# A change to a kernel

A Trainium2 kernel in Tile for eight cores. Each change is traced through the code before it is run; then its result is given, and at the end why.

## The inputs

From the reference program:

~~~python
D_MODEL = 1024
BATCH = 1
SEQ = 1024
DEPTH = 2
MEM_LEN = 256
EPS = 1e-6
Q_BLOCK = 128
A_HEADS = 8
A_QK_DIM = 64
A_V_DIM = 2 * A_QK_DIM
A_WIDTH = A_HEADS * A_V_DIM
B_WIDTH = D_MODEL // 2
CONV_W = 3
C_HEADS = 12
C_DIM = 128
C_WIDTH = C_HEADS * C_DIM
X_HEADS = 4
X_DIM = 128
X_WIDTH = X_HEADS * X_DIM
EVEN_MIX = A_WIDTH + B_WIDTH + X_WIDTH
ODD_MIX = C_WIDTH + X_WIDTH
EVEN_IN = 4 * A_WIDTH + 4 * B_WIDTH + 2 * X_WIDTH
ODD_IN = 4 * C_WIDTH + C_HEADS + 2 * X_WIDTH
kernel_name = "hybrid_diffattn_shortconv_fox_memxattn"
_drawn_inputs = setup_float32
def setup_float32(seed: int = 0) -> dict:
    key = jax.random.key(0)
    ks = jax.random.split(key, 32)
    it = iter(range(32))
    ne = (DEPTH + 1) // 2
    no = DEPTH // 2
    def nrm(shape, scale):
        return scale * jax.random.normal(ks[next(it)], shape, jnp.float32)
    def gain(shape):
        return 1.0 + 0.02 * jax.random.normal(ks[next(it)], shape, jnp.float32)
    return {
        "x": nrm((BATCH, SEQ, D_MODEL), 1.0),
        "mem": nrm((BATCH, MEM_LEN, D_MODEL), 1.0),
        "e_norm_g": gain((ne, D_MODEL)),
        "e_w_in": nrm((ne, D_MODEL, EVEN_IN), D_MODEL ** -0.5),
        "e_w_out": nrm((ne, EVEN_MIX, D_MODEL), EVEN_MIX ** -0.5),
        "e_a_q_norm_g": gain((ne, A_QK_DIM)),
        "e_a_k_norm_g": gain((ne, A_QK_DIM)),
        "e_a_lambda": nrm((ne, 4, A_QK_DIM), 0.1),
        "e_a_out_norm_g": gain((ne, A_V_DIM)),
        "e_b_conv_w": nrm((ne, CONV_W, B_WIDTH), CONV_W ** -0.5),
        "e_b_conv_b": nrm((ne, B_WIDTH), 0.02),
        "e_x_q_norm_g": gain((ne, X_DIM)),
        "e_x_k_norm_g": gain((ne, X_DIM)),
        "e_mem_norm_g": gain((ne, D_MODEL)),
        "e_w_mem_kv": nrm((ne, D_MODEL, 2 * X_WIDTH), D_MODEL ** -0.5),
        "o_norm_g": gain((no, D_MODEL)),
        "o_w_in": nrm((no, D_MODEL, ODD_IN), D_MODEL ** -0.5),
        "o_w_out": nrm((no, ODD_MIX, D_MODEL), ODD_MIX ** -0.5),
        "o_c_q_norm_g": gain((no, C_DIM)),
        "o_c_k_norm_g": gain((no, C_DIM)),
        "o_c_forget_b": 3.0 + nrm((no, C_HEADS), 0.5),
        "o_x_q_norm_g": gain((no, X_DIM)),
        "o_x_k_norm_g": gain((no, X_DIM)),
        "o_mem_norm_g": gain((no, D_MODEL)),
        "o_w_mem_kv": nrm((no, D_MODEL, 2 * X_WIDTH), D_MODEL ** -0.5),
    }
def setup_float32(seed=0):
    import zlib
    import numpy as np
    out = dict(_drawn_inputs(seed))
    spreads = {}
    factors = {'e_norm_g': 3.353,
     'e_a_q_norm_g': 8.0,
     'e_a_k_norm_g': 8.0,
     'e_a_out_norm_g': 8.0,
     'e_b_conv_b': 8.0,
     'e_x_q_norm_g': 8.0,
     'e_x_k_norm_g': 8.0,
     'e_mem_norm_g': 8.0,
     'o_norm_g': 8.0,
     'o_c_q_norm_g': 8.0,
     'o_c_k_norm_g': 8.0,
     'o_x_q_norm_g': 8.0,
     'o_x_k_norm_g': 8.0,
     'o_mem_norm_g': 8.0}
    for name, (base, spread) in spreads.items():
        noise = np.random.default_rng([zlib.crc32(name.encode()), seed]).standard_normal(out[name].shape)
        drawn = base * np.exp(spread * noise) if base else spread * noise
        out[name] = __import__('jax').numpy.asarray(drawn.astype(out[name].dtype))
    for name, factor in factors.items():
        out[name] = (out[name] * factor).astype(out[name].dtype)
    return out
def setup_inputs():
    return {k: jnp.asarray(v).astype(jnp.bfloat16) for k, v in setup_float32(0).items()}
~~~

## The kernel

This version passes the check below. Parts that the changes do not touch are left out, as marked.

~~~python
import contextlib
import math
import concourse.bass as bass
from concourse import mybir
F32 = mybir.dt.float32
F16 = mybir.dt.float16
BF16 = mybir.dt.bfloat16
ALU = mybir.AluOpType
ACT = mybir.ActivationFunctionType
AX = mybir.AxisListType
GROUPS = [list(range(8))]
EPS = 1e-6
BIG = 1.0e30
def bc(ap, axis, n):
    a = ap.unsqueeze(axis)
    shape = list(a.shape)
    shape[axis] = n
# ... lines 18 to 24 stand in the diff
        while tasks and tasks[0][0] <= tick:
            active.append(tasks.pop(0)[1])
# ... lines 27 to 37 stand in the diff
        active = alive
        tick += 1
def kernel(tc, ins, outs):
    nc = tc.nc
    out = outs[0]
    pid_s = nc.sync.partition_id()
    pid_v = nc.vector.partition_id()
    pid_p = nc.tensor.partition_id()
    par_v, pair_v = pid_v % 2, pid_v // 2
    par_s, pair_s = pid_s % 2, pid_s // 2
    par_p = pid_p % 2
    v, s, g, pe = nc.vector, nc.scalar, nc.gpsimd, nc.tensor
    x, mem = ins["x"], ins["mem"]
    with contextlib.ExitStack() as st:
        cp = st.enter_context(tc.sbuf_pool(name="cp", bufs=1))
# ... lines 53 to 63 stand in the diff
            return pT.tile([128, 1024 if dt != F32 else 512], dt, name="tps")
        def colload(dst, src, off, k0=0, k1=8):
            nc.sync.dma_start(out=dst, in_=src[128 * k0:128 * k1, bass.ds(off, 128)].rearrange("(k p) c -> p k c", p=128))
        xt, memt = [None] * 8, [None] * 2
        W0c = wp.tile([128, 8, 1024], F16, name="W0c", tag="W0c")
        W0 = W0c[:, :, 0:512]
        Wc = W0c[:, :, 512:1024].rearrange("p k (b c) -> p k b c", b=4)
        Wx = wp.tile([128, 8, 256], F16, name="Wx", tag="Wx")
        Wm = [wp.tile([128, 8, 256], F16, name="Wm0", tag="Wm"), None]
        WO0 = wp.tile([128, 16, 1024], BF16, name="WO0", tag="WO")
        xs = wp.tile([128, 1024], BF16, name="xs")
        XT = wp.tile([128, 6, 1024], BF16, name="XT", tag="W1")
        W1_ = [None]
        n_x = [0]
        W1s = wp.tile([128, 8, 512], BF16, name="W1s")
        Wf = wp.tile([128, 8, 12], BF16, name="Wf")
        wi0, wi1 = ins["e_w_in"][0], ins["o_w_in"][0]
# ... lines 81 to 83 left out
        def loadx(t):
            xt[t] = xtile(f"xt{t}")
            nc.sync.dma_start(out=xt[t], in_=x[0, 128 * t:128 * (t + 1), :])
        prow = cp.tile([64, 128], BF16, name="prow")
        prows = {}
        def row(name, src, r, n=1):
# ... lines 90 to 105 left out
        small.append(lambda: nc.sync.dma_start(out=prow[40:43, :], in_=ins["e_b_conv_w"][0][:, bass.ds(pair_s * 128, 128)]))
        small.append(lambda: nc.sync.dma_start(out=prow[43:44, :], in_=ins["e_b_conv_b"][0:1, bass.ds(pair_s * 128, 128)]))
        gout = cp.tile([128, 128], BF16, name="gout")
        lamr = cp.tile([128, 256], BF16, name="lamr")
        fb = cp.tile([128, 12], BF16, name="fb")
        small.append(lambda: nc.sync.dma_start(out=gout[:], in_=ins["e_a_out_norm_g"][0].partition_broadcast(128)))
        small.append(lambda: nc.sync.dma_start(out=lamr[:], in_=ins["e_a_lambda"][0].rearrange("a d -> (a d)").partition_broadcast(128)))
        small.append(lambda: nc.sync.dma_start(out=fb[:], in_=ins["o_c_forget_b"][0].partition_broadcast(128)))
        def some(n):
            for _ in range(n):
                if small:
                    small.pop(0)()
        v.memset(prow[:], 0.0)
# ... lines 119 to 127 stand in the diff
        for t in range(2):
            memt[t] = xtile(f"memt{t}")
            nc.sync.dma_start(out=memt[t], in_=mem[0, 128 * t:128 * (t + 1), :])
            some(3)
        loadx(3)
        for b in range(2):
            colload(Wm[0][:, :, 128 * b:128 * (b + 1)].bitcast(BF16), ins["e_w_mem_kv"][0], pair_s * 128 + 512 * b)
        some(99)
        def loader():
            loadx(4)
            for b in range(2):
                colload(Wx[:, :, 128 * b:128 * (b + 1)].bitcast(BF16), wi0, pair_s * 128 + 6144 + 512 * b)
# ... lines 140 to 142 left out
            for b in (1, 0, 2, 3):
                colload(Wc[:, :, b, :].bitcast(BF16), wi0, pair_s * 128 + 4096 + 512 * b)
# ... lines 145 to 161 left out
        def load_W1(src):
            nc_off = [hA, hA + 1536, hB + 1536, hA + 3072, hB + 3072, hA + 4608]
            W1 = W1_[0] = wp.tile([128, 8, 768], BF16, name="W1", tag="W1")
            gate(Wf[0:1, 0, 0:1], src)
            nc.sync.dma_start(out=Wf[:], in_=wi1[:, 6144:6156].rearrange("(k p) c -> p k c", p=128))
            for i, off in enumerate(nc_off):
                gate(W1[0:1, 0, 128 * i:128 * i + 1], src)
                colload(W1[:, :, 128 * i:128 * (i + 1)], wi1, off)
        def load_W1s(src):
            for i, off in enumerate([hB, pair_s * 128 + 6156, hB + 4608, pair_s * 128 + 6668]):
                gate(W1s[0:1, 0, 128 * i:128 * i + 1], src)
                colload(W1s[:, :, 128 * i:128 * (i + 1)], wi1, off)
            Wm[1] = wp.tile([128, 8, 256], F16, name="Wm1", tag="Wm")
            for b in range(2):
                d = Wm[1][:, :, 128 * b:128 * (b + 1)].bitcast(BF16)
                gate(d[0:1, 0, 0:1], src)
                colload(d, ins["o_w_mem_kv"][0], pair_s * 128 + 512 * b)
        ones16 = cp.tile([128, 128], F16, name="ones16")
        g.memset(ones16[:], 1.0)
        id16 = cp.tile([128, 128], F16, name="id16")
        g.affine_select(out=id16[:], in_=ones16[:], compare_op=ALU.is_equal, fill=0.0, base=0,
                        pattern=[[-1, 128]], channel_multiplier=1)
        idb = cp.tile([128, 128], BF16, name="idb")
        g.tensor_copy(out=idb[:], in_=id16[:])
        nhalf = cp.tile([128, 8], F32, name="nhalf")
        g.memset(nhalf[:], -0.5)
        def rstd(dst, src, n):
# ... lines 189 to 207 stand in the diff
        cmask = cp.tile([128, 128], BF16, name="cmask")
        g.affine_select(out=cmask[:], in_=zb[:, 0:128], compare_op=ALU.is_ge, fill=BIG, base=0,
                        pattern=[[-1, 128]], channel_multiplier=1)
        sl8 = cp.tile([128, 8], F32, name="sl8")
        for h in range(8):
            v.memset(sl8[:, h:h + 1], 2.0 ** (-(h + 1)))
        slope = cp.tile([128, 1], F32, name="slope")
        v.tensor_copy(out=slope[:], in_=sl8[:, bass.ds(pid_v, 1)])
        AL = wp.tile([128, 1024], F32, name="AL", tag="AL")
        g.iota(AL[:], pattern=[[1, 1024]], base=0, channel_multiplier=0, allow_small_or_imprecise_dtypes=True)
        v.tensor_scalar(out=AL[:], in0=AL[:], scalar1=slope[:], scalar2=-1.0, op0=ALU.mult, op1=ALU.mult)
# ... lines 219 to 223 left out
        P = {}
        pcol = cp.tile([128, 64], F32, name="pcol")
        ge, gme, gmo, go = (pcol[:, 8 * i_:8 * i_ + 8] for i_ in range(4))
        def pcols(a, b):
            tp = tps(BF16)
            if a == 0:
                pe.transpose(tp[:, 0:8], grow[:], idb[0:8, 0:8])
            else:
                pe.transpose(tp[:, 0:64], prow[:], idb[0:64, 0:64])
            v.tensor_copy(out=pcol[:, a:b], in_=tp[:, a:b])
# ... lines 234 to 240 left out
        def params1():
# ... lines 242 to 251 left out
            nlam = cp.tile([128, 1], F32, name="nlam")
# ... lines 253 to 255 left out
        def params2():
            P["gX0"] = prod("gX0", "exq", "exk", 128 ** -0.5)
            P["gC1"] = prod("gC1", "ocq", "ock", -(128 ** -0.5))
            P["gX1"] = prod("gX1", "oxq", "oxk", 128 ** -0.5)
            P["cwf"], P["cbf"] = pcol[:, 40:43], pcol[:, 43:44]
            xsT = wp.tile([128, 8, 128], BF16, name="xsT")
            P["xsT"] = xsT
        def resid():
            tp = tps(BF16)
            for k in range(8):
                pe.transpose(tp[:, 128 * k:128 * (k + 1)], xs[:, 128 * k:128 * (k + 1)], idb[:])
            v.tensor_copy(out=P["xsT"][:], in_=tp[:].rearrange("p (k q) -> p k q", k=8))
        def consts1():
            smask2 = cp.tile([128, 2, 256], BF16, name="smask2")
# ... lines 270 to 272 left out
            smask = cp.tile([128, 256], BF16, name="smask")
            v.tensor_copy(out=smask[:], in_=smask2[:, bass.ds(par_v, 1), :].rearrange("p a b -> p (a b)"))
            onesb = cp.tile([128, 8], BF16, name="onesb")
            g.memset(onesb[:], 1.0)
            idf = cp.tile([64, 64], F32, name="idf")
            g.tensor_copy(out=idf[:], in_=id16[0:64, 0:64])
            P["onesb"], P["idf"] = onesb, idf
            onesf = cp.tile([128, 128], F32, name="onesf")
            g.memset(onesf[:], 1.0)
            tri = cp.tile([128, 128], F32, name="tri")
# ... lines 283 to 310 stand in the diff
            for t in range(2):
# ... lines 312 to 323 stand in the diff
            yield
            tp = tps()
            for t in range(2):
                pe.transpose(tp[:, 128 * t:128 * (t + 1)], kn[:, t, :], id16[:])
            v.tensor_copy(out=mkT[l][:], in_=tp[:, 0:256])
        def silu2(src, n, name, bufs=2, scale=0.5):
            th = w2.tile([128, n], F32, name="th" + name, bufs=bufs)
            s.activation(out=th[:], in_=src, func=ACT.Tanh, scale=scale)
            z = w3.tile([128, n], F32, name="z" + name, bufs=1 if name == "c" else 3 if name in "dx" else 2)
            v.scalar_tensor_tensor(out=z[:], in0=th[:], scalar=1.0, in1=src, op0=ALU.add, op1=ALU.mult)
            return z
        def exp_rows(ps, n, nm, name, w, sign=-1.0):
            Pt = w2.tile([128, w], F16, name="P" + name)
            l = w3.tile([128, 1], F32, name="l" + name)
            s.activation(out=Pt[:, 0:n], in_=ps, func=ACT.Exp, bias=nm[:], scale=sign, accum_out=l[:])
            rl = w3.tile([128, 1], F32, name="rl" + name)
            v.reciprocal(out=rl[:], in_=l[:])
            return Pt, rl
        def rowmax(ps, name):
            nm = w3.tile([128, 1], F32, name="nm" + name)
            v.tensor_reduce(out=nm[:], in_=ps, axis=AX.X, op=ALU.max, negate=True)
            return nm
        def biasmax(ps, bias, name):
            nm = w3.tile([128, 1], F32, name="nm" + name)
# ... lines 348 to 356 left out
        def pv_finish(Pt, rl, nblk, vfn, gz, dst, on_act):
            tp = tps()
# ... lines 359 to 361 left out
            if on_act:
                s.copy(out=PT[:, 0:128 * nblk], in_=tp[:, 0:128 * nblk])
            else:
                v.tensor_copy(out=PT[:, 0:128 * nblk], in_=tp[:, 0:128 * nblk])
            yield
            o = tps(F32)
            for kb in range(nblk):
                pe.matmul(o[:, 0:128], lhsT=PT[:, 128 * kb:128 * (kb + 1)], rhs=vfn(kb), start=(kb == 0), stop=(kb == nblk - 1))
            y = w3.tile([128, 128], F16, name="y")
            v.scalar_tensor_tensor(out=y[:], in0=o[:, 0:128], scalar=rl[:], in1=gz, op0=ALU.mult, op1=ALU.mult)
            yield
            y_out(y, dst)
        def y_out(y, dst):
            tp2 = tps()
            pe.transpose(tp2[:, 0:128], y[:], id16[:])
            v.tensor_copy(out=dst, in_=tp2[:, 0:128].rearrange("p (c r) -> p c r", c=4))
        ys = [[wp.tile([128, 8, 128], F16, name=f"ys{l}{h}", tag=f"ys{h}") for h in range(2)] for l in range(2)]
        h1 = [wp.tile([128, 8, 64], F32, name=f"h1{h}") for h in range(2)]
        def xattn(l, i, qT, gz):
            ps = prj()
            pe.matmul(ps[:, 0:256], lhsT=qT, rhs=mkT[l][:], start=True, stop=True)
            nm = rowmax(ps[:, 0:256], "x")
            Pt, rl = exp_rows(ps[:, 0:256], 256, nm, "x", 256, sign=1.0)
            yield
            a = i % 2
# ... lines 387 to 408 stand in the diff
            for k in range(8):
                pe.matmul(ps[:], lhsT=uT[h][:, k, c0:c0 + 128], rhs=W0[:, k, :], start=(k == 0), stop=(k == 7))
# ... lines 411 to 417 stand in the diff
            gz = w3.tile([128, 128], F32, name="gzd", bufs=4)
            g.tensor_tensor(out=gz[:], in0=z[:], in1=P["goutf"][:], op=ALU.mult)
            yield
            qn = w2.tile([128, 4, 64], F16, name="qn")
            v.tensor_tensor(out=qn[:], in0=qk, in1=bc(qss[:], 2, 64), op=ALU.mult)
            yield
            tp = tps()
            qf = qn[:].rearrange("p a d -> p (a d)")
            for b in range(2):
                pe.transpose(tp[:, 128 * b:128 * (b + 1)], qf[:, 128 * b:128 * (b + 1)], id16[:])
            Qs = [Q0[j][t % 3] for j in range(2)]
            v.tensor_copy(out=K0[:, 128 * t:128 * (t + 1)], in_=tp[:, 128:256])
            for j in range(2):
                r0 = 64 * j
                v.tensor_scalar(out=Qs[j][r0:r0 + 64, :], in0=tp[r0:r0 + 64, 0:128], scalar1=P["gA0"][r0:r0 + 64, :], scalar2=None, op0=ALU.mult)
            yield
# ... lines 434 to 440 stand in the diff
                pe.matmul(S[:, 128 * t:n], lhsT=idb[:], rhs=cmask[:], start=False, stop=True)
                nm = biasmax(S[:, 0:n], AL[:, 0:n], f"d{j}")
                Ps.append(exp_rows(S[:, 0:n], n, nm, f"d{j}", 1024))
# ... lines 444 to 450 stand in the diff
            AT = w2.tile([128, 1024], F16, name="PT", bufs=2)
            for q0 in range(0, t + 1, 4):
                q1 = min(t + 1, q0 + 4)
                ap = tps(F32)
                for kb in range(q0, q1):
                    for j in range(2):
                        pe.matmul(ap[:, 128 * (kb - q0):128 * (kb - q0 + 1)], lhsT=Ps[j][0][:, 128 * kb:128 * (kb + 1)], rhs=D[j][:],
                                  start=(j == 0), stop=(j == 1))
                s.copy(out=AT[:, 128 * q0:128 * q1], in_=ap[:, 0:128 * (q1 - q0)])
            yield
            o = prj()
            for kb in range(t + 1):
                pe.matmul(o[:, 0:128], lhsT=AT[:, 128 * kb:128 * (kb + 1)], rhs=QKVZ[kb][:, 256:384], start=(kb == 0), stop=(kb == t))
            jk = w2.tile([128, 1024], BF16, name="osq", tag="junk", bufs=1)
            oss = w3.tile([128, 1], F32, name="oss")
            s.activation(out=jk[:, 0:128], in_=o[:, 0:128], func=ACT.Square, accum_out=oss[:])
            og = w3.tile([128, 128], F32, name="og", bufs=2)
            v.tensor_tensor(out=og[:], in0=o[:, 0:128], in1=gz[:], op=ALU.mult)
# ... lines 469 to 475 stand in the diff
        def x0(i):
            h, a = i // 2, i % 2
# ... lines 478 to 490 stand in the diff
            rstd(qss[:], qss[:], 128)
            z = silu2(A[:, 128:256], 128, "x")
            yield
            qn = w2.tile([128, 128], F16, name="xn")
            v.tensor_scalar(out=qn[:], in0=A[:, 0:128], scalar1=qss[:], scalar2=None, op0=ALU.mult)
            yield
            tp = tps()
            pe.transpose(tp[:, 0:128], qn[:], id16[:])
            xqT = w2.tile([128, 128], F16, name="xqT")
            s.activation(out=xqT[:], in_=tp[:, 0:128], func=ACT.Copy, scale=P["gX0"][:])
            yield
            yield from xattn(0, i, xqT[:], z[:])
# ... lines 503 to 509 stand in the diff
                ps = prj()
                for a in range(2):
                    for k in range(8):
# ... lines 513 to 536 stand in the diff
            with tc.collective(replica_groups=GROUPS, shared_outs=[dst], sems=1) as cc:
                (recv,) = cc.sems
                inc = cc.remote_dma_broadcast_einops(dst, src, remote_sem=recv, rearrange="R p S f -> S p R f")
                cc.wait_inc(recv, inc, acquire=[dst])
        def allg(src, dst, pat):
            with tc.collective(replica_groups=GROUPS, shared_outs=[dst], sems=1) as cc:
                (recv,) = cc.sems
                inc = cc.remote_dma_broadcast_einops(dst, src, remote_sem=recv, repeat=pat)
                cc.wait_inc(recv, inc, acquire=[dst])
# ... lines 546 to 549 left out
        def outproj(l, h, WO):
            rY = wp.tile([128, 8, 128], F16, name=f"rY{l}{h}", tag=f"rY{h}")
            a2a(ys[l][h][:], rY[:])
            P["rY"] = rY
# ... lines 554 to 556 left out
            ps = prj()
            for m in range(8):
                for i, (rh, row_) in enumerate(kts):
                    pe.matmul(ps[:, 64 * m:64 * m + 64], lhsT=WO[:, row_, 128 * m:128 * m + 128], rhs=rh,
                              start=(i == 0), stop=(i == 15))
                if m == 3:
# ... lines 563 to 569 stand in the diff
                if ps is None:
                    yield
            if h == 0:
                load_W1(P["rY"][0:1, 0, 0:1])
            hT = h1[h]
            p3 = ps[:].rearrange("p (k q) -> p k q", k=8)
            v.tensor_tensor(out=hT[:], in0=p3, in1=P["xsT"][:, :, 64 * h:64 * h + 64], op=ALU.add)
            sq = w2.tile([128, 8, 64], BF16, name="hsq", tag="hsq", bufs=1)
            s.activation(out=sq[:], in_=hT[:], func=ACT.Square)
            hg = w2.tile([128, 8, 64], F32, name="hg", tag="hg", bufs=1)
            v.tensor_tensor(out=hg[:], in0=hT[:], in1=bc(go, 2, 64), op=ALU.mult)
            yield
            pm = prj()
            for k in range(8):
                pe.matmul(pm[0:64, 0:1], lhsT=sq[:, k, :], rhs=P["onesb"][:, 0:1], start=(k == 0), stop=(k == 7))
            rs = w2.tile([64, 1], F32, name="rs")
            v.tensor_scalar(out=rs[:], in0=pm[0:64, 0:1], scalar1=1.0 / 1024, scalar2=EPS, op0=ALU.mult, op1=ALU.add)
            g.tensor_tensor(out=rs[:], in0=rs[:], in1=nhalf[0:64, 0:1], op=ALU.pow)
            yield
            rb = prj()
# ... lines 590 to 596 stand in the diff
        K1 = wp.tile([128, 2, 1024], F16, name="K1", tag="Wx")
        QKV1 = [None] * 8
        VZ1 = [wp.tile([128, 256], F16, name=f"vz{t}") for t in range(8)]
        Bc = [wp.tile([128, 1024], F32, name=f"Bc{j}", tag=("AL", "Bc1")[j]) for j in range(2)]
        lf = wp.tile([128, 8, 2], F32, name="lf")
        pre = wp.tile([128, 8, 2], F32, name="pre")
        def gates(h):
            if h == 0:
                load_W1s(uR[0][0:1, 0, 0, 0:1])
                Wf2 = cp.tile([128, 8, 2], F16, name="Wf2")
                fb2 = cp.tile([128, 2], F32, name="fb2")
                for j, c in ((0, pair_v * 3 + par_v * 2), (1, pair_v * 3 + 1)):
                    v.tensor_copy(out=Wf2[:, :, j], in_=Wf[:, :, bass.ds(c, 1)].rearrange("p k o -> p (k o)"))
                    v.tensor_copy(out=fb2[:, j:j + 1], in_=fb[:, bass.ds(c, 1)])
                P["Wf2"], P["fb2"] = Wf2, fb2
                v.memset(pre[:, 0, :], 0.0)
            else:
                WO1[0] = wp.tile([128, 16, 1024], BF16, name="WO1", tag="WO")
                for a in range(4):
                    gate(WO1[0][0:1, 4 * a, 0:1], uR[1][0:1, 0, 0, 0:1])
# ... lines 617 to 633 stand in the diff
            v.tensor_scalar(out=fm[:], in0=fx[:], scalar1=0.0, scalar2=None, op0=ALU.min)
            fa = w2.tile([128, 4, 2], F32, name="fa")
            v.scalar_tensor_tensor(out=fa[:], in0=fm[:], scalar=2.0, in1=fx[:], op0=ALU.mult, op1=ALU.subtract)
            s.activation(out=fa[:], in_=fa[:], func=ACT.Exp)
            s.activation(out=fa[:], in_=fa[:], func=ACT.Ln, bias=1.0)
            v.tensor_tensor(out=lf[:, 4 * h:4 * h + 4, :], in0=fm[:], in1=fa[:], op=ALU.subtract)
            for t in range(4 * h, min(7, 4 * h + 4)):
                v.tensor_tensor(out=pre[:, t + 1, :], in0=pre[:, t, :], in1=lf[:, t, :], op=ALU.add)
            yield
            pc = tps(F32)
            pe.matmul(pc[:, 0:8], lhsT=P["tri"][:], rhs=lf[:, 4 * h:4 * h + 4, :].rearrange("p a b -> p (a b)"), start=True, stop=False)
            pe.matmul(pc[:, 0:8], lhsT=P["onesf"][:], rhs=pre[:, 4 * h:4 * h + 4, :].rearrange("p a b -> p (a b)"), start=False, stop=True)
            cum = w2.tile([128, 8], F32, name="cum")
            v.tensor_copy(out=cum[:], in_=pc[:, 0:8])
            spl = w2.tile([128, 3, 8], BF16, name="spl")
            for i in range(3):
                v.tensor_copy(out=spl[:, i, :], in_=cum[:])
                if i < 2:
                    v.tensor_tensor(out=cum[:], in0=cum[:], in1=spl[:, i, :], op=ALU.subtract)
            yield
            for j in range(2):
                pb = tps(F32)
                for t in range(4):
                    for i in range(3):
                        pe.matmul(pb[:, 128 * t:128 * t + 128], lhsT=spl[:, i, 2 * t + j:2 * t + j + 1].broadcast_to([128, 128]),
                                  rhs=idb[:], start=(i == 0), stop=(i == 2))
                s.copy(out=Bc[j][:, 512 * h:512 * h + 512], in_=pb[:])
# ... lines 661 to 667 stand in the diff
            pe.matmul(S[:, mlo:n], lhsT=idb[:], rhs=mask, start=False, stop=True)
            nm = biasmax(S[:, 0:n], Bc[j][:, 0:n], f"d{j}")
            Pt, rl = exp_rows(S[:, 0:n], n, nm, f"d{j}", 1024)
# ... lines 671 to 683 stand in the diff
            qk = A[:, 0:384].rearrange("p (a d) -> p a d", a=3)
            qss = head_norm(qk, 3, 128, "1")
            gz = silu2(VZ1[t][:, 128:256], 128, "d", scale=1.0)
            yield
            qn = w2.tile([128, 3, 128], F16, name="qn1")
            v.tensor_tensor(out=qn[:], in0=qk, in1=bc(qss[:], 2, 128), op=ALU.mult)
            yield
            tp = tps()
            for b in range(3):
                pe.transpose(tp[:, 128 * b:128 * (b + 1)], qn[:, b, :], id16[:])
            qT = w2.tile([128, 128], F16, name="qT1")
            s.activation(out=qT[:], in_=tp[:, 0:128], func=ACT.Copy, scale=P["gC1"][:])
            v.tensor_copy(out=K1[:, :, 128 * t:128 * (t + 1)], in_=tp[:, 128:384].rearrange("p (j q) -> p j q", j=2))
            yield
            a, e = (t % 4) // 2, t % 2
            yield from fox(1, qT[:], 0, t + 1, cmask[:], 128 * t, lambda kb: QKV1[kb][:, 384:512], gz[:],
                           ys[1][h][:, 4 * a:4 * a + 4, 32 * e:32 * e + 32])
        def b1(i):
# ... lines 702 to 708 stand in the diff
            qss = head_norm(qk, 2, 128, "2")
            gz = silu2(A[:, 256:512], 256, "b", bufs=1)
            yield
            qn = w2.tile([128, 2, 128], F16, name="qn2")
            v.tensor_tensor(out=qn[:], in0=qk, in1=bc(qss[:], 2, 128), op=ALU.mult)
            yield
            tp = tps()
            for b in range(2):
                pe.transpose(tp[:, 128 * b:128 * (b + 1)], qn[:, b, :], id16[:])
            qT = w2.tile([128, 2, 128], F16, name="qT2")
            s.activation(out=qT[:, 0, :], in_=tp[:, 0:128], func=ACT.Copy, scale=P["gC1"][:])
            s.activation(out=qT[:, 1, :], in_=tp[:, 128:256], func=ACT.Copy, scale=P["gX1"][:])
            yield
            gb = fox(1, qT[:, 0, :], 1, 2 * i + 2, P["smask"][:], 256 * i, lambda kb: VZ1[kb][:, 0:128], gz[:, 0:128],
# ... lines 723 to 725 left out
            while live:
                for q in list(live):
                    try:
                        next(q)
# ... lines 730 to 733 left out
        def exch1(h):
            ps = None
            for ps in outproj(1, h, WO1[0]):
                if ps is None:
                    yield
            h2T = w2.tile([128, 8, 64], BF16, name="h2T", tag="hsq", bufs=1)
            v.tensor_tensor(out=h2T[:], in0=ps[:].rearrange("p (k q) -> p k q", k=8), in1=h1[h][:], op=ALU.add)
            yield
# ... lines 742 to 748 stand in the diff
            fin = wp.tile([64, 8, 1024], BF16, name=f"fin{h}", tag="W0c")
            allg(h2[:], fin[:], "R p f -> S p R f")
            yield
            for a in range(2):
                for e in range(2):
                    r0 = 512 * h + 256 * a + 128 * e
# ... lines 755 to 760 left out
        tasks = [(2 * t, tile0(t)) for t in range(4)] + [(9 + 2 * t, tile0(4 + t)) for t in range(4)]
        tasks += [(2, loader())]
        tasks += [(1, mem_norm(0)), (2, mem_norm(1)), (4, mem_kv(0)), (3, once(consts1)), (9, once(resid))]
        tasks += [(6, x0(0)), (10, x0(1)), (8, conv(0)), (15, x0(2)), (19, x0(3)), (17, conv(1))]
        tasks += [(17, exch0(0)), (26, exch0(1))]
        T1 = 26
        tasks += [(T1, gates(0)), (T1 + 1, mem_kv(1))]
        tasks += [(T1 + 1 + 2 * t, tile1(t)) for t in range(4)]
        tasks += [(T1 + 3, b1(0)), (T1 + 7, b1(1))]
        T2 = T1 + 9
        tasks += [(T2, gates(1))]
# ... lines 772 to 775 stand in the diff
~~~

## The check

Each version is built for the chip and then run in the instruction-level simulator with its race detector on. The run must end, and the outputs must be finite and agree with the reference within bounds. A version can fail by a data race, a semaphore race, a deadlock, NaN or inf, wrong values, a read of memory that it has not written, or a refusal by the build. The simulator fills memory that was never written with NaN and refuses most reads of bytes that still belong to an earlier tile. Tile gives a tile its slot at its first write; tiles of one tag take their slots in the order in which the code first writes them, while other ready work may be reordered; a deadlock over slots is found when the kernel is built.

## Change 1, to the kernel above

~~~diff
--- before.py
+++ after.py
@@ -18,7 +18,7 @@
     return a.broadcast_to(shape)
 def input_shard_spec():
     return {}
-def run(tc, tasks):
+def run(tasks):
     tasks = sorted(tasks, key=lambda a: a[0])
     active, tick = [], 0
     while tasks or active:
@@ -27,11 +27,7 @@
         alive = []
         for gen in active:
             try:
-                if gen.gi_code.co_name.startswith("exch"):
-                    with tc.high_priority():
-                        next(gen)
-                else:
-                    next(gen)
+                next(gen)
                 alive.append(gen)
             except StopIteration:
                 pass
@@ -53,11 +49,16 @@
         wp = st.enter_context(tc.sbuf_pool(name="wp", bufs=1))
         w2 = st.enter_context(tc.sbuf_pool(name="w2", bufs=2))
         w3 = st.enter_context(tc.sbuf_pool(name="w3", bufs=3))
-        pS = st.enter_context(tc.psum_pool(name="pS", bufs=2))
+        pS = st.enter_context(tc.psum_pool(name="pS", bufs=1))
         pP = st.enter_context(tc.psum_pool(name="pP", bufs=2))
         pT = st.enter_context(tc.psum_pool(name="pT", bufs=2))
-        def big(p=128):
-            return pS.tile([p, 1024], F32, name="big")
+        SB = pS.tile([128, 2048], F32, name="big")
+        n_s = [0]
+        def big(n):
+            w_ = 2 if n > 512 else 1
+            i = (n_s[0] + w_ - 1) // w_ * w_ % 4
+            n_s[0] = i + w_
+            return SB[:, 512 * i:512 * (i + w_)]
         def prj():
             return pP.tile([128, 512], F32, name="prj")
         def tps(dt=F16):
@@ -119,9 +120,10 @@
         grow = cp.tile([8, 128], BF16, name="grow")
         loadx(0)
         nc.sync.dma_start(out=grow[:], in_=ins["e_norm_g"][0].rearrange("(k p) -> k p", p=128))
-        for b in range(4):
-            colload(W0[:, :, 128 * b:128 * (b + 1)].bitcast(BF16), wi0, pid_s * 128 + 1024 * b)
-            some(2)
+        for k in range(0, 8, 4):
+            for b in range(4):
+                colload(W0[:, k:k + 4, 128 * b:128 * (b + 1)].bitcast(BF16), wi0, pid_s * 128 + 1024 * b, k, k + 4)
+        some(8)
         for t in (1, 2):
             loadx(t)
             some(3)
@@ -189,19 +191,19 @@
             w_ = dst.shape[1]
             g.tensor_scalar(out=dst, in0=src, scalar1=1.0 / n, scalar2=EPS, op0=ALU.mult, op1=ALU.add)
             g.tensor_tensor(out=dst, in0=dst, in1=nhalf[:, 0:w_] if dst.shape[0] == 128 else nhalf[0:dst.shape[0], 0:w_], op=ALU.pow)
-        uT = [wp.tile([128, 8, 514], F16, name=f"uT{h}", tag=f"uT{h}") for h in range(2)]
+        uT = [wp.tile([128, 8, 514], BF16, name=f"uT{h}", tag=f"uT{h}") for h in range(2)]
         K0 = wp.tile([128, 1024], F16, name="K0")
         QKVZ = [wp.tile([128, 512], F16, name=f"qkvz{t}") for t in range(8)]
         Q0 = [[wp.tile([128, 128], F16, name=f"Q0{j}_{b}") for b in range(3)] for j in range(2)]
-        def norm_tok(src, p, name):
+        rsx = cp.tile([128, 9], F32, name="rsx")
+        rsm = cp.tile([128, 2], F32, name="rsm")
+        rsm5 = cp.tile([128, 2], F32, name="rsm5")
+        g.memset(rsx[:, 0:1], 0.0)
+        def rms_tok(src, dst):
             jk = w2.tile([128, 1024], BF16, name="sqj", tag="junk", bufs=1)
             ss = w3.tile([128, 1], F32, name="ss")
-            s.activation(out=jk[0:p], in_=src, func=ACT.Square, accum_out=ss[0:p])
-            rstd(ss[0:p], ss[0:p], 1024)
-            yield None
-            un = w2.tile([128, 1024], F16, name="un")
-            v.tensor_scalar(out=un[0:p], in0=src, scalar1=ss[0:p], scalar2=None, op0=ALU.mult)
-            yield un
+            s.activation(out=jk[:], in_=src, func=ACT.Square, accum_out=ss[:])
+            rstd(dst, ss[:], 1024)
         v.memset(uT[0][:, :, 0:2], 0.0)
         zb = cp.tile([128, 256], BF16, name="zb")
         g.memset(zb[:], 0.0)
@@ -283,28 +285,26 @@
             g.affine_select(out=tri[:], in_=onesf[:], compare_op=ALU.is_ge, fill=0.0, base=0,
                             pattern=[[1, 128]], channel_multiplier=-1)
             P["smask"], P["onesf"], P["tri"] = smask, onesf, tri
-        def fold(W, gk, k, w, on_act=False):
+        def fold(W, gk, k, eng):
             wk = W[:, k] if len(W.shape) == 3 else W[:, k].rearrange("p a b -> p (a b)")
-            if on_act:
+            if eng is s:
                 s.activation(out=wk, in_=wk.bitcast(BF16), func=ACT.Copy, scale=gk[:, k:k + 1])
             else:
-                v.tensor_scalar(out=wk, in0=wk.bitcast(BF16), scalar1=gk[:, k:k + 1], scalar2=None, op0=ALU.mult)
-        mT = wp.tile([128, 8, 256], F16, name="mT")
+                eng.tensor_scalar(out=wk, in0=wk.bitcast(BF16), scalar1=gk[:, k:k + 1], scalar2=None, op0=ALU.mult)
+        mT = wp.tile([128, 8, 256], BF16, name="mT")
         mkT = [wp.tile([128, 256], F16, name=f"mkT{l}") for l in range(2)]
         mv = [wp.tile([128, 2, 128], F16, name=f"mv{l}") for l in range(2)]
         def mem_norm(t):
-            gen = norm_tok(memt[t], 128, "m")
-            next(gen)
-            yield
-            un = next(gen)
-            yield
-            tp = tps()
-            for k in range(8):
-                pe.transpose(tp[:, 128 * k:128 * (k + 1)], un[:, 128 * k:128 * (k + 1)], id16[:])
+            rms_tok(memt[t], rsm[:, t:t + 1])
+            g.tensor_scalar(out=rsm5[:, t:t + 1], in0=rsm[:, t:t + 1], scalar1=0.5, scalar2=None, op0=ALU.mult)
+            tp = tps(BF16)
+            for k in range(8):
+                pe.transpose(tp[:, 128 * k:128 * (k + 1)], memt[t][:, 128 * k:128 * (k + 1)], idb[:])
+            yield
             s.copy(out=mT[:, :, 128 * t:128 * (t + 1)], in_=tp[:].rearrange("p (k q) -> p k q", k=8))
         def mem_kv(l):
             for k in range(8):
-                fold(Wm[l], (gme, gmo)[l], k, 256)
+                fold(Wm[l], (gme, gmo)[l], k, g)
             yield
             ps = prj()
             pr = ps[:].rearrange("p (t c) -> p t c", t=2)
@@ -312,12 +312,13 @@
                 for k in range(8):
                     pe.matmul(pr[:, t, :], lhsT=mT[:, k, 128 * t:128 * (t + 1)], rhs=Wm[l][:, k, :],
                               start=(k == 0), stop=(k == 7))
-            s.activation(out=mv[l][:], in_=pr[:, :, 128:256], func=ACT.Copy, scale=0.5)
             ksq = w2.tile([128, 2, 128], F32, name="ksq", tag="qsq", bufs=1)
-            s.activation(out=ksq[:], in_=pr[:, :, 0:128], func=ACT.Square)
             kss = w3.tile([128, 2], F32, name="kss")
-            v.tensor_reduce(out=kss[:], in_=ksq[:], axis=AX.X, op=ALU.add)
+            for t in range(2):
+                s.activation(out=mv[l][:, t, :], in_=pr[:, t, 128:256], func=ACT.Copy, scale=rsm5[:, t:t + 1])
+                s.activation(out=ksq[:, t, :], in_=pr[:, t, 0:128], func=ACT.Square, scale=rsm[:, t:t + 1], accum_out=kss[:, t:t + 1])
             rstd(kss[:], kss[:], 128)
+            g.tensor_tensor(out=kss[:], in0=kss[:], in1=rsm[:], op=ALU.mult)
             yield
             kn = w2.tile([128, 2, 128], F16, name="kn")
             v.tensor_tensor(out=kn[:], in0=pr[:, :, 0:128], in1=bc(kss[:], 2, 128), op=ALU.mult)
@@ -387,22 +388,19 @@
             yield from pv_finish(Pt, rl, 2, lambda kb: mv[l][:, kb, :], gz, ys[l][i // 2][:, 4 * a:4 * a + 4, 64:96], True)
         def tile0(t):
             h, c0 = t // 4, 2 + 128 * (t % 4)
-            gen = norm_tok(xt[t], 128, "t")
-            next(gen)
-            yield
-            un = next(gen)
-            yield
-            tp = tps()
-            for k in range(8):
-                pe.transpose(tp[:, 128 * k:128 * (k + 1)], un[:, 128 * k:128 * (k + 1)], id16[:])
+            rms_tok(xt[t], rsx[:, 1 + t:2 + t])
+            if t == 0:
+                pcols(0, 8)
+            tp = tps(BF16)
+            for k in range(8):
+                pe.transpose(tp[:, 128 * k:128 * (k + 1)], xt[t][:, 128 * k:128 * (k + 1)], idb[:])
             v.tensor_copy(out=uT[h][:, :, c0:c0 + 128], in_=tp[:].rearrange("p (k q) -> p k q", k=8))
             if t == 3:
                 v.tensor_copy(out=uT[1][:, :, 0:2], in_=uT[0][:, :, 512:514])
             yield
             if t == 0:
-                pcols(0, 8)
                 for k in range(8):
-                    fold(W0, ge, k, 512)
+                    fold(W0, ge, k, s if k % 2 else v)
                 pcols(8, 64)
                 params()
             ps = prj()
@@ -411,7 +409,7 @@
             if t == 0:
                 params1()
             A = QKVZ[t]
-            s.copy(out=A[:], in_=ps[:])
+            s.activation(out=A[:], in_=ps[:], func=ACT.Copy, scale=rsx[:, 1 + t:2 + t])
             qk = A[:, 0:256].rearrange("p (a d) -> p a d", a=4)
             qss = head_norm(qk, 4, 64, "d")
             z = silu2(A[:, 384:512], 128, "d")
@@ -434,7 +432,7 @@
             n = 128 * (t + 1)
             Ps = []
             for j in range(2):
-                S = big()
+                S = big(n)
                 for c in range(0, n, 512):
                     c1 = min(n, c + 512)
                     pe.matmul(S[:, c:c1], lhsT=Qs[j][:], rhs=K0[:, c:c1], start=True, stop=c1 != n)
@@ -444,7 +442,7 @@
             D = []
             for j in range(2):
                 d = w3.tile([128, 128], F16, name=f"diag{j}")
-                v.tensor_scalar(out=d[:], in0=id16[:], scalar1=Ps[j][1][:], scalar2=P["nlam"][:] if j else None,
+                g.tensor_scalar(out=d[:], in0=id16[:], scalar1=Ps[j][1][:], scalar2=P["nlam"][:] if j else None,
                                 op0=ALU.mult, **(dict(op1=ALU.mult) if j else {}))
                 D.append(d)
             yield
@@ -469,7 +467,7 @@
             rstd(oss[:], oss[:], 128)
             yield
             y = w3.tile([128, 128], F16, name="y")
-            v.tensor_scalar(out=y[:], in0=og[:], scalar1=oss[:], scalar2=None, op0=ALU.mult)
+            g.tensor_scalar(out=y[:], in0=og[:], scalar1=oss[:], scalar2=None, op0=ALU.mult)
             yield
             a, e = (t % 4) // 2, t % 2
             y_out(y, ys[0][h][:, 4 * a:4 * a + 4, 32 * e:32 * e + 32])
@@ -478,13 +476,15 @@
             if i == 0:
                 params2()
                 for k in range(8):
-                    fold(Wx, ge, k, 256)
+                    fold(Wx, ge, k, g)
                 yield
             ps = prj()
             for k in range(8):
                 pe.matmul(ps[:, 0:256], lhsT=uT[h][:, k, bass.ds(par_p * 128 + (256 * a + 2), 128)], rhs=Wx[:, k, :], start=(k == 0), stop=(k == 7))
+            rsp = w3.tile([128, 1], F32, name="rsp")
+            v.tensor_copy(out=rsp[:], in_=rsx[:, bass.ds(par_v + (1 + 2 * i), 1)])
             A = w2.tile([128, 256], F16, name="xqz")
-            s.copy(out=A[:], in_=ps[:, 0:256])
+            s.activation(out=A[:], in_=ps[:, 0:256], func=ACT.Copy, scale=rsp[:])
             jk = w2.tile([128, 1024], BF16, name="xsq", tag="junk", bufs=1)
             qss = w3.tile([128, 1], F32, name="xss")
             s.activation(out=jk[:, 0:128], in_=A[:, 0:128], func=ACT.Square, accum_out=qss[:])
@@ -503,7 +503,7 @@
         def conv(h):
             if h == 0:
                 for k in range(8):
-                    fold(Wc, ge, k, 512, on_act=True)
+                    fold(Wc, ge, k, g)
                 yield
             pss = {}
             def proj(b, off, n):
@@ -513,24 +513,43 @@
                         pe.matmul(ps[:, n * a:n * a + n], lhsT=Wc[:, k, b, :],
                                   rhs=uT[h][:, k, bass.ds(par_p * 128 + (256 * a + off), n)], start=(k == 0), stop=(k == 7))
                 return ps[:, 0:2 * n].rearrange("p (a q) -> p a q", a=2)
+            hl = w2.tile([128, 2, 5], BF16, name="hl")
+            r5 = rsx[:, 4 * h:4 * h + 5]
+            g.tensor_copy(out=hl[:, 0, :], in_=r5)
+            g.tensor_tensor(out=hl[:, 1, :], in0=r5, in1=hl[:, 0, :], op=ALU.subtract)
+            pr = prj()
+            for a in range(2):
+                for o_, n_, sh, c_ in ((2, 128, 1, 0), (0, 2, 0, 126)):
+                    for j in range(2):
+                        pe.matmul(pr[:, 130 * a + o_:130 * a + o_ + n_],
+                                  lhsT=hl[:, j, bass.ds(par_p + (2 * a + sh), 1)].broadcast_to([128, 128]),
+                                  rhs=idb[:, c_:c_ + n_], start=(j == 0), stop=(j == 1))
+            R = w2.tile([128, 2, 130], F32, name="Rr", bufs=1)
+            s.copy(out=R[:], in_=pr[:, 0:260].rearrange("p (a q) -> p a q", a=2))
+            R2 = R[:, :, 2:130]
+            yield
             pc = proj(1, 0, 130)
             bcs = w2.tile([128, 2, 130], F32, name="bcs", bufs=1)
-            s.copy(out=bcs[:], in_=pc)
+            v.tensor_tensor(out=bcs[:], in0=pc, in1=R[:], op=ALU.mult)
             yield
             ph = proj(0, 0, 130)
             tt = w2.tile([128, 2, 130], F32, name="tt", bufs=1)
             v.tensor_tensor(out=tt[:], in0=ph, in1=bcs[:], op=ALU.mult)
+            g.tensor_tensor(out=tt[:], in0=tt[:], in1=R[:], op=ALU.mult)
             yield
             cwf, cbf = P["cwf"], P["cbf"]
             c0 = w2.tile([128, 2, 128], F32, name="c0", bufs=1)
-            v.tensor_scalar(out=c0[:], in0=tt[:, :, 2:130], scalar1=cwf[:, 2:3], scalar2=cbf[:], op0=ALU.mult, op1=ALU.add)
+            g.tensor_scalar(out=c0[:], in0=tt[:, :, 2:130], scalar1=cwf[:, 2:3], scalar2=cbf[:], op0=ALU.mult, op1=ALU.add)
             v.scalar_tensor_tensor(out=c0[:], in0=tt[:, :, 1:129], scalar=cwf[:, 1:2], in1=c0[:], op0=ALU.mult, op1=ALU.add)
             v.scalar_tensor_tensor(out=c0[:], in0=tt[:, :, 0:128], scalar=cwf[:, 0:1], in1=c0[:], op0=ALU.mult, op1=ALU.add)
+            g.tensor_tensor(out=c0[:], in0=c0[:], in1=R2, op=ALU.mult)
             pbb = proj(2, 2, 128)
             v.tensor_tensor(out=c0[:], in0=pbb, in1=c0[:], op=ALU.mult)
             yield
             pbz = proj(3, 2, 128)
-            z = silu2(pbz.rearrange("p a q -> p (a q)"), 256, "c", bufs=1)
+            zf = w2.tile([128, 2, 128], F32, name="zf", tag="bcs", bufs=1)
+            v.tensor_tensor(out=zf[:], in0=pbz, in1=R2, op=ALU.mult)
+            z = silu2(zf[:].rearrange("p a q -> p (a q)"), 256, "c", bufs=1)
             v.scalar_tensor_tensor(out=ys[0][h][:, :, 96:128], in0=z[:].rearrange("p (s r) -> p s r", s=8), scalar=0.5,
                                    in1=c0[:].rearrange("p a (c r) -> p (a c) r", c=4), op0=ALU.mult, op1=ALU.mult)
         def a2a(src, dst):
@@ -563,7 +582,8 @@
                     yield
             yield ps
         uR = [None, None]
-        u1 = [None, None]
+        def ut(h, t, k):
+            return uR[h][:, 4 * (t // 2):4 * (t // 2) + 4, k, 32 * (t % 2):32 * (t % 2) + 32]
         def exch0(h):
             ps = None
             for ps in outproj(0, h, WO0):
@@ -590,7 +610,7 @@
             pe.matmul(rb[:, 0:64], lhsT=rs[:].broadcast_to([64, 128]), rhs=P["idf"][:], start=True, stop=True)
             uS = w2.tile([128, 8, 64], F16, name="uS", bufs=1)
             v.tensor_tensor(out=uS[:], in0=hg[:], in1=bc(rb[:, 0:64], 1, 8), op=ALU.mult)
-            uR[h] = wp.tile([128, 8, 8, 64], F16, name=f"uR{h}", tag="uR")
+            uR[h] = wp.tile([128, 8, 8, 64], F16, name=f"uR{h}", tag=f"uT{h}")
             allg(uS[:], uR[h][:], "R p k f -> S p R k f")
             yield
         WO1 = [None]
@@ -617,17 +637,10 @@
                     nc.sync.dma_start(
                         out=WO1[0][:, 4 * a:4 * a + 4, :],
                         in_=ins["o_w_out"][0][512 * a:512 * a + 512, :].rearrange("(k p) c -> p k c", p=128))
-            u1[h] = wp.tile([128, 8, 514], F16, name=f"u1{h}", tag=f"uT{h}")
-            for t in range(4):
-                a, e = t // 2, t % 2
-                src = uR[h][:, 4 * a:4 * a + 4, :, 32 * e:32 * e + 32].rearrange("p c k r -> p k c r")
-                dst = u1[h][:, :, 128 * t:128 * t + 128].rearrange("p k (c r) -> p k c r", c=4)
-                v.tensor_copy(out=dst, in_=src)
-            yield
             pf = tps(F32)
             for t in range(4):
                 for k in range(8):
-                    pe.matmul(pf[:, 2 * t:2 * t + 2], lhsT=u1[h][:, k, 128 * t:128 * t + 128], rhs=P["Wf2"][:, k, :], start=(k == 0), stop=(k == 7))
+                    pe.matmul(pf[:, 2 * t:2 * t + 2], lhsT=ut(h, t, k), rhs=P["Wf2"][:, k, :], start=(k == 0), stop=(k == 7))
             fx = w2.tile([128, 4, 2], F32, name="fx")
             v.tensor_tensor(out=fx[:], in0=pf[:, 0:8].rearrange("p (a b) -> p a b", a=4), in1=bc(P["fb2"][:], 1, 4), op=ALU.add)
             fm = w2.tile([128, 4, 2], F32, name="fm")
@@ -661,7 +674,7 @@
             yield
         def fox(l, qT, j, nblk, mask, mlo, vfn, gz, dst):
             n = 128 * nblk
-            S = big()
+            S = big(n)
             for c in range(0, n, 512):
                 c1 = min(n, c + 512)
                 pe.matmul(S[:, c:c1], lhsT=qT, rhs=K1[:, j, c:c1], start=True, stop=not (mlo < c1))
@@ -671,13 +684,13 @@
             yield
             yield from pv_finish(Pt, rl, nblk, vfn, gz, dst, j == 1)
         def tile1(t):
-            h, c0 = t // 4, 128 * (t % 4)
+            h = t // 4
             ps, ps2 = prj(), prj()
             W1 = W1_[0]
             for k in range(8):
-                pe.matmul(ps[:], lhsT=u1[h][:, k, c0:c0 + 128], rhs=W1[:, k, 0:512], start=(k == 0), stop=(k == 7))
-            for k in range(8):
-                pe.matmul(ps2[:, 0:256], lhsT=u1[h][:, k, c0:c0 + 128], rhs=W1[:, k, 512:768], start=(k == 0), stop=(k == 7))
+                pe.matmul(ps[:], lhsT=ut(h, t % 4, k), rhs=W1[:, k, 0:512], start=(k == 0), stop=(k == 7))
+            for k in range(8):
+                pe.matmul(ps2[:, 0:256], lhsT=ut(h, t % 4, k), rhs=W1[:, k, 512:768], start=(k == 0), stop=(k == 7))
             A = QKV1[t] = wp.tile([128, 512], F16, name=f"qkv1{t}", tag=f"qkvz{t}")
             s.copy(out=A[:], in_=ps[:])
             s.activation(out=VZ1[t][:], in_=ps2[:, 0:256], func=ACT.Copy, scale=0.5)
@@ -702,7 +715,7 @@
             h, a = i // 2, i % 2
             ps = prj()
             for k in range(8):
-                pe.matmul(ps[:], lhsT=u1[h][:, k, bass.ds(par_p * 128 + 256 * a, 128)], rhs=W1s[:, k, :], start=(k == 0), stop=(k == 7))
+                pe.matmul(ps[:], lhsT=uR[h][:, 4 * a:4 * a + 4, k, bass.ds(par_p * 32, 32)], rhs=W1s[:, k, :], start=(k == 0), stop=(k == 7))
             A = w2.tile([128, 512], F16, name="bqz")
             s.copy(out=A[:], in_=ps[:])
             qk = A[:, 0:256].rearrange("p (a d) -> p a d", a=2)
@@ -742,7 +755,7 @@
             tp = tps(BF16)
             for k in range(8):
                 pe.transpose(tp[0:64, 128 * k:128 * k + 128], h2T[:, k, :], idb[:])
-            h2 = w2.tile([64, 1024], BF16, name="h2", tag="un")
+            h2 = w2.tile([64, 1024], BF16, name="h2", bufs=1)
             s.copy(out=h2[:, 0:512], in_=tp[0:64, 0:512])
             v.tensor_copy(out=h2[:, 512:1024], in_=tp[0:64, 512:1024])
             yield
@@ -772,4 +785,4 @@
         tasks += [(T2 + 1 + 2 * t, tile1(4 + t)) for t in range(4)]
         tasks += [(T2 + 3, b1(2)), (T2 + 7, b1(3))]
         tasks += [(T2 + 6, exch1(0)), (T2 + 16, exch1(1))]
-        run(tc, tasks)
+        run(tasks)
~~~

### Trace

1. Hunks in order.
 - `run` loses `tc` and the `tc.high_priority()` branch.
 - `pS` becomes one [128,2048] F32 tile `SB`, cut by `big(n)`.
 - The W0 loads are split by k halves.
 - `uT` and `mT` become BF16. `rsx`, `rsm` and `rsm5` are new, and `rms_tok` replaces `norm_tok`.
 - `fold` takes an engine.
 - `mem_norm`, `mem_kv`, `tile0` and `x0` transpose raw inputs and scale after the matmul.
 - The `diag` and `y` products move to GpSimd.
 - `conv` gains `hl`, `R` and `zf`.
 - `uR{h}` moves to tag `uT{h}`. `u1` goes away and `ut` slices `uR`.
 - `h2` gets its own tag with one buffer.

2. `run(tasks)` only drops a scheduling priority. Both call and definition change, and program order within each tick is unchanged.

3. `SB` is 2048 × 4 = 8192 bytes, four banks. With `pP` 2 and `pT` 2 the total is eight, as before. `big(128)` gives i=0, then 1, 2, 3, and n_s=4 gives 0. For n=640, w_=2: n_s=1 gives (1+1)//2*2 = 2, then n_s=4 gives 0. No slice passes column 2048, and every start is a 2 KiB boundary. Can an S be overwritten before it is read? In `tile0` and `fox` the matmuls, `biasmax` and `exp_rows` stand in one step with no yield, so each reader precedes the next `big` in program order. The cross-engine same-bank order is generated, because all accesses are to one tile. The mask matmul with `start=False` falls in the last chunk's bank, where that chunk's `start=True` set the bits. Closed.

4. `colload(W0[:, k:k + 4, ...], ..., k, k + 4)` takes rows 128k to 128(k+4), so k=0 and 4 cover all eight slabs. `grow` is still loaded before `pcols(0, 8)`. The same eight small loads have been issued by that point.

5. BF16 `uT` against F16 `W0`: is a mixed pair legal? `outproj` already multiplies BF16 `WO` by F16 data arriving in `rY`, so the pairing of 16-bit types is present and checked. The transposes use `tps(BF16)`, BF16 input and `idb`, so output dtype equals input dtype, as PSUM requires of a transpose.

6. Are the x slots still safe? `tile0` reads `xt[t]` only in its first step now, where a later step also read it earlier. Any reload that followed the old reads also follows these. `rsx` column 1+t is written there too. `tile0(0)` calls `pcols(0, 8)` before its folds, so `ge` exists. `pcols(8, 64)` runs at tick 1, before `mem_kv(0)` at tick 4 uses `gme`.

7. `mem_norm` holds `tp` over a yield. `mem_norm(0)` writes at tick 1 and its copy is issued at tick 2, before `tile0(1)` starts. The copy depends only on those transposes, so no slot cycle forms. In `mem_kv`, `kss` sums (rsm·k)², becomes its reciprocal RMS, and is multiplied by `rsm`; kn = k·rsm·r is the former result. `rsm5` carries the former 0.5. Partition is the token within tile t, matching `rsm[:, t:t+1]`.

8. `x0`: matmul columns for i cover tile 2i+par, and `rsp` reads column par+1+2i, tile 2i+par. i=0 reads column 1 or 2 at tick 7, written at ticks 0 and 2. i=3 reads 7 or 8 at tick 19, written at 13 and 15.

9. GpSimd operands: `diag` takes `id16`, `rl` and `nlam`; `y` takes `og`; the folds take weights; `c0`, `tt` and `R` are SBUF tiles. None is PSUM, which the Trainium skill's PSUM page forbids GpSimd. PSUM operands `pc`, `ph`, `pbb` and `pbz` are read on VectorE, one per instruction.

10. `conv` `R`: r5 for h=0 is columns 0 to 4, for h=1 columns 4 to 8. Column 0 comes from `g.memset(rsx[:, 0:1], 0.0)`. For a=1, par=1 the main index is 1+3=4, the fourth tile, and the halo index is 3 with identity columns 126 and 127, the previous tile's last two tokens. Multiplying a broadcast column by identity leaves r[token] on all partitions. Column 4 is written at tick 6 and read at 9; column 8 is written at 15 and read at 17.
 Do four groups in one bank clear each other? Each group's pair finishes before the next `start=True`, which clears bits and not data, and the column ranges 2–129, 0–1, 132–259 and 130–131 are disjoint. Closed by the PSUM rule.

11. `tt` = ph·(pc·R)·R, the product of two normalized projections; the bias enters before `R2`, which normalizes `pbb` alone. `zf` shares tag `bcs`: the only reader of `bcs` is the `tt` product two steps earlier, so the single slot is released. conv(0) ends around tick 13, and conv(1) starts at 17. No cycle.

12. `uR{h}` needs 8·8·64·2 = 8192 bytes in a slot of 8·514·2 = 8224. Could peers write into it while `uT[h]` is read? Readers of `uT[0]` are `tile0(0..3)`, `x0(0)`, `x0(1)` and conv(0), all issued by about tick 13; `exch0(0)` starts at 17. For `uT[1]`, conv(1) and `x0(3)` start by 19, and `exch0(1)` starts at 26. The new tile's first write waits for release, and `shared_outs=[dst]` puts that tile under the collective's handshake, as it did when both halves shared tag `uR`. Now the halves no longer contend.

13. `ut(h, t, k)` takes chunks 4(t//2) to +4 and rows 32(t%2) to +32: shape [128,4,32], column order (c r), exactly what the removed copy produced. t=3 gives chunks 4:8 and rows 32:64. `b1` with par gives chunk block a and rows 32·par, tile 2a+par. Is a two-level stationary operand legal? Dim 0 is still the partition and later dims step inside the row: [512,4],[1,32], 128 columns, fitting the operand form the SBUF page gives. The builder's own check of the lhsT rank is not printed. `gates` read `uR[h]` in its first step before too, so the removed yield moves no read ahead of the producer.

14. `h2` with one buffer adds 2048 bytes where two `un` buffers of 2048 and the separate 8192-byte `uR` slot go away; `R` adds 1040. Space shrinks. The second `h2` waits for the first broadcast, which needs nothing of the second half's `h2`.

15. No hunk yields a failure. The riskiest new access is the strided stationary read of `uR` in the old `uT` slot, closed by `shared_outs=[dst]` and the matching (c r) order in `ut`. The residual doubt is an unseen builder check on that operand or a schedule shifted by the lost priority. The forecast is a pass.

Verdict before the run: it passes the check (chance of passing: 79 in 100).

### Result

The version was refused by the build.

~~~text
AssertionError: matmul: the stationary operand (lhsT) lowers to [[4096, 128], [512, 4], [1, 32]], which must be a [K, M] pattern with exactly one free dimension (got 3 dims including the partition dim); slice or rearrange lhsT so its free dims merge (the compiler back end: "RHS AP can only have one free dimension")
~~~

## Trying a fix

Step 13 met this operand and waved it through. `ut` returns `[4096, 128], [512, 4], [1, 32]`: 512 is one sender's 8·64 row, so four senders' 32 columns never merge into one free dimension. `b1` has the same shape. Both need a contiguous 128-column operand, which a local copy supplies.

~~~diff
--- before.py
+++ after.py
@@ -583,6 +583,7 @@
             yield ps
         uR = [None, None]
+        u1 = [None, None]
         def ut(h, t, k):
-            return uR[h][:, 4 * (t // 2):4 * (t // 2) + 4, k, 32 * (t % 2):32 * (t % 2) + 32]
+            return u1[h][:, k, 128 * t:128 * t + 128]
         def exch0(h):
             ps = None
@@ -638,4 +639,10 @@
                         out=WO1[0][:, 4 * a:4 * a + 4, :],
                         in_=ins["o_w_out"][0][512 * a:512 * a + 512, :].rearrange("(k p) c -> p k c", p=128))
+            u1[h] = wp.tile([128, 8, 512], F16, name=f"u1{h}", tag="u1")
+            for t in range(4):
+                a, e = t // 2, t % 2
+                src = uR[h][:, 4 * a:4 * a + 4, :, 32 * e:32 * e + 32].rearrange("p c k r -> p k c r")
+                dst = u1[h][:, :, 128 * t:128 * t + 128].rearrange("p k (c r) -> p k c r", c=4)
+                v.tensor_copy(out=dst, in_=src)
             pf = tps(F32)
             for t in range(4):
@@ -716,5 +723,5 @@
             ps = prj()
             for k in range(8):
-                pe.matmul(ps[:], lhsT=uR[h][:, 4 * a:4 * a + 4, k, bass.ds(par_p * 32, 32)], rhs=W1s[:, k, :], start=(k == 0), stop=(k == 7))
+                pe.matmul(ps[:], lhsT=u1[h][:, k, bass.ds(par_p * 128 + 256 * a, 128)], rhs=W1s[:, k, :], start=(k == 0), stop=(k == 7))
             A = w2.tile([128, 512], F16, name="bqz")
             s.copy(out=A[:], in_=ps[:])
~~~

Every stationary read of the gathered data becomes one run of 128 columns, in the copy's former order. The single `u1` slot takes 8192 bytes, what the old `uR` slot gave back. Its second tile is written at tick 35, after the last half-0 reads at tick 33, so no slot cycle forms. The doubt left is a second fault in the unchanged parts of the change that the build stop hid, such as the cut `SB` tile or the receive in the `uT` slot. Chance of passing: 72 in 100.

The patched version passed the check.

The run confirms that `u1` operands pass the build, and that `uR{h}` in tag `uT{h}` works with them; no hunk was tested alone, and nothing was run on a chip. The patch cures the fault, because every operand is really one run. The text before the patch asks for a contiguous operand, which is stricter than the rule: one free dimension is enough, and the broadcast columns of `spl` pass though they are not contiguous. It gives up reading `uR` directly, and its single `u1` slot makes half 1's copies wait for half 0's last reads. The former tags, `uR` shared and `uT{h}` for `u1`, were another place.

## Why change 1 failed

The rule is the one that the build's message states: the stationary operand of a matmul must be a [K, M] pattern with exactly one free dimension, so the dimensions after the partition have to merge into one. Before the change, the copy in `gates` protected these lines. It rearranged each received piece by `p c k r -> p k c r` into `u1`, whose slices `u1[h][:, k, 128 * t:128 * t + 128]` are one run. The change removed that copy and passed slices of `uR` as `lhsT` in `gates`, `tile1` and `b1`.

On a chip. The build refuses this version, so no program exists and nothing reaches a chip.

The trace in hindsight. Step 13 reached the deciding place. It asked whether a two-level stationary operand is legal, then leaned on the SBUF page's general operand form, noting that the builder's check of the lhsT rank was not printed. The general form could not close the question. The printed code gave a warning: the version before copied `uR` into `u1` in `gates` before any matmul used it, and every other stationary operand printed there is a single run or one broadcast column. Step 15 named this read the riskiest and kept an unseen builder check as a residual doubt, yet called the read closed by `shared_outs=[dst]` and the column order, neither of which bears on that check. The patched version puts the copy back.

Step 14's "needs nothing of the second half" was asserted without quoting a line.

To carry over. When a change drops a staging copy and feeds a matmul's `lhsT` straight from a larger tile, write the slice as steps and counts and check that its free dimensions merge into one; the general operand form does not settle this for the stationary operand.
